# A change to a kernel

A Trainium2 kernel in raw Bass. Each change is traced through the code before it is run; then its result is given, and at the end why.

## The inputs

From the reference program:

~~~python
D_MODEL = 1024
BATCH = 1
SEQ = 256
DEPTH = 1
GRID_W = 64
MEM_LEN = 256
HG_HEADS = 8
HG_DIM = 128
HG_WIDTH = HG_HEADS * HG_DIM
HG_CHUNK = 64
NA_HEADS = 8
NA_DIM = 64
NA_WIDTH = NA_HEADS * NA_DIM
NA_KH = 8
NA_KW = 16
CA_HEADS = 4
CA_DIM = 128
CA_WIDTH = CA_HEADS * CA_DIM
N_BRANCH = 3
D_FF = 2816
CONV_W = 3
EPS = 1e-6
F_FLOOR = 1e-12
MASK_NEG = -1e30
IN_SIZES = (HG_WIDTH,) * 5 + (NA_WIDTH,) * 3 + (CA_WIDTH,) + (D_MODEL,) * N_BRANCH
IN_COLS = sum(IN_SIZES)
DEPTH_2 = 2
N_MIXERS = 2
N_RWKV_LAYERS = (DEPTH_2 + 1) // 2
N_GMLP_LAYERS = DEPTH_2 // 2
N_MEM = 256
RWKV_HEAD = 64
RWKV_HEADS = D_MODEL // RWKV_HEAD
LORA_DECAY = 64
LORA_AAA = 64
LORA_GATE = 160
GN_EPS = 64e-5
GMLP_CHUNK = 128
GMLP_WIDTH = 2 * D_MODEL
GMLP_GROUP_DIM = 128
GMLP_GROUPS = GMLP_WIDTH // GMLP_GROUP_DIM
XATTN_HEADS = 4
XATTN_HEAD_DIM = D_MODEL // XATTN_HEADS
RMS_EPS = 1e-6
_drawn_inputs = setup_inputs
def setup_inputs(seed=0):
    out = dict(first_inputs(seed))
    for name, value in second_inputs(seed + 1).items():
        if name != "x":
            out[name + "_2"] = value
    return out
def setup_inputs(seed=0):
    import zlib
    import numpy as np
    out = dict(_drawn_inputs(seed))
    spreads = {}
    factors = {'norm_mix': 3.487,
     'hg_gnorm': 4.847,
     'na_rpb': 3.557,
     'mem_norm': 8.0,
     'conv_b': 5.129,
     'mem_norm_2': 6.436,
     'xattn_norm_2': 8.0,
     'rwkv_w1_2': 4.467,
     'rwkv_w2_2': 4.595,
     'rwkv_k_k_2': 3.447,
     'rwkv_ln_b_2': 8.0,
     'gmlp_v_norm_2': 6.969,
     'ffn2_norm_2': 3.661,
     'gmlp_b_s_2': 2.883}
    for name, (base, spread) in spreads.items():
        noise = np.random.default_rng([zlib.crc32(name.encode()), seed]).standard_normal(out[name].shape)
        drawn = base * np.exp(spread * noise) if base else spread * noise
        out[name] = __import__('jax').numpy.asarray(drawn.astype(out[name].dtype))
    for name, factor in factors.items():
        out[name] = (out[name] * factor).astype(out[name].dtype)
    return out
~~~

## The kernel

This version passes the check below. Parts that the changes do not touch are left out, as marked.

~~~python
from contextlib import ExitStack
import numpy as np
import concourse.bass as bass
from concourse import mybir
F32 = mybir.dt.float32
F32R = mybir.dt.float32r
I32 = mybir.dt.int32
ALU = mybir.AluOpType
ACT = mybir.ActivationFunctionType
AX = mybir.AxisListType.X
P = 128
D = 1024
KT = D // P
T = 256
TB = T // P
FF = 2816
FIT = FF // 256
FP = KT * T
HG_H, HG_D = 8, 128
NA_H, NA_D, NA_COLS, NA_WIN = 8, 64, 64, 16
# ... lines 21 to 30 left out
BANKS = 4
# ... lines 32 to 62 left out
SEG, BLK = {}, {}
_seg = _blk = 0
for _name, _banks, _blocks in SEGMENTS:
    SEG[_name], BLK[_name] = _seg, _blk
    _seg += _banks
    _blk += _blocks
N_BLK = _blk
OPERAND = {n: i for i, n in enumerate(
    ["mem", "mix0", "hg", "merged", "ffn0", "ffn1", "rw0", "rw1", "rw2", "rw3", "rw4", "rw5", "lora", "rw_o", "mem2",
     "x0", "ffn2", "ffn3", "mix2", "gm0", "gm1", "x1", "ffn4"])}
# ... lines 73 to 84 stand in the diff
rw_t rw_t_sb rw_m rw_m_sb rw_lm rw_y rw_y_sb rw_z rw_z_sb rw_rhs rw_rhs_sb rw_u rw_u_sb rw_ds rw_s rw_yt
rw_yt_sb rw_mean rw_cent rw_sq rw_var rw_varsb rw_std rw_out gm_vnorm gm_vstd gm_vout gm_mask gm_mix gm_mixed
""".split()
class Bag:
    pass
class Link:
    def __init__(self, eng, sem):
        self.eng, self.sem, self.n, self.iv = eng, sem, 0, 0
    def __call__(self, ins):
        self.n += 1
        ins.then_inc(self.sem, 1)
        self.eng.wait_ge(self.sem, self.n + self.iv)
# ... lines 97 to 101 left out
def build(nc, a):
    ctx = ExitStack()
    with ctx:
# ... lines 105 to 114 left out
        t.h, (t.h_r,) = both("h")
        t.sq, (t.sq_r,) = both("sq")
        t.work, (t.work_r,) = both("work")
# ... lines 118 to 120 left out
        t.pages, t.page_r = both("pages", N_PAGES)
        t.page = [t.pages[:, i * FP:(i + 1) * FP] for i in range(N_PAGES)]
        t.const = sb("const", [P, N_CONST])
        t.param = sb("param", [P, N_PARAM])
        t.rstd = sb("rstd", [P, T])
# ... lines 126 to 129 left out
        t.ps = ctx.enter_context(nc.psum_tensor("ps", [P, 8, 512], F32))
# ... lines 131 to 134 left out
        def _(sp):
            load_program(sp, a, t, s)
        @block.tensor
        def _(pe):
            tensor_program(pe, t, s)
        @block.scalar
        def _(act):
            scalar_program(act, a, t, s)
        @block.vector
        def _(dve):
            vector_program(dve, t, s)
        @block.gpsimd
        def _(pool):
# ... lines 148 to 150 left out
def par(t, name, i=0, n=1):
    c = PCOL[name] + i
    return t.param[:, c:c + n]
def tiles(ap, n=KT):
    return ap.rearrange("p (n t) -> p n t", n=n)
def load_program(sp, a, t, s):
    def load(n, slot, first=False):
        if not first:
            sp.wait_ge(s["low_done"], n * 2 - 2)
        src = a.stream[n] if isinstance(n, int) else a.stream[bass.ds(n, 1)].rearrange("a p n -> p (a n)")
# ... lines 161 to 165 left out
        load(n, n, first=True)
    sp.dma_start(t.x[:], a.x_t).then_inc(s["x_in"], 16)
    for row in range(T // NA_COLS):
        part = slice(NA_COLS * (1 - row % 2), NA_COLS * (2 - row % 2))
        dst = t.page[14 + row // 2][part, :].rearrange("p (h r c) -> p h r c", h=NA_H, r=4)
# ... lines 171 to 178 left out
def tensor_program(pe, t, s):
    ps = t.ps
# ... lines 181 to 192 left out
    def up_block(n, bank, b, act, name=None):
        bank_free(n)
        for hf in range(2):
# ... lines 196 to 204 left out
            mm.then_inc(s["piece_done"], 1)
    def token_block(n, bank, b, act, name=None):
        bank_free(n)
        for hf in range(2):
# ... lines 209 to 216 left out
            mm.then_inc(s["piece_done"], 1)
    def half_project(seg, act):
        for n in range(4):
# ... lines 220 to 226 left out
            mm.then_inc(s["piece_done"], 1)
    def project(seg, act, first=0, n=4, groups=1, token=False, name=None):
        n0, b0 = SEG[seg] + first, BLK[seg] + first
        body = token_block if token else up_block
        if groups > 1:
            with pe.Fori(0, groups) as i:
                for k in range(n):
                    body(i * n + (n0 + k), (n0 + k) % BANKS, At(i * n + (b0 + k), b0 + k), act)
            return
        for k in range(n):
            body(n0 + k, (n0 + k) % BANKS, b0 + k, act, None if k else name)
    def operand_part(name, k):
        if name and k % 2 == 0:
            pe.wait_ge(s["op_low"], 4 * OPERAND[name] + (k // 2 + 1))
    def operand(name):
        pe.wait_ge(s["op_low"], 4 * (OPERAND[name] + 1))
    def norm_sum(name):
        for hf in range(2):
            pe.wait_ge(s["norm_part"], 2 * NORM[name] + hf + 1)
            mm = pe.matmul(ps[:, 4, 0:T], cst(t, "ones"), t.work[:, hf * T:(hf + 1) * T], start=hf == 0, stop=hf == 1)
# ... lines 247 to 253 stand in the diff
            hid = hidden_parts(t, buf)
            for k in range(2):
                w = piece(blk, k)
                for j in range(KT):
                    mm = split_mm(ps[:, 4 + j // 2, (j % 2) * T:(j % 2 + 1) * T], [x[:, j * P:(j + 1) * P] for x in w],
# ... lines 259 to 265 stand in the diff
            pe.matmul(ps[:, bank, :], t.zrow[:, :], t.zrow[:, 0:1].broadcast_to([P, 512]), start=True, stop=True,
                      skip_group_check=True)
        with pe.Fori(0, (FIT - 1) // 2) as i:
            for k in range(2):
                r = b + 2 + 3 * k
                for j in range(2):
                    m = n + 2 + 2 * k + j
                    up_block(i * 4 + m, m % BANKS, At(i * 6 + (r + j), r + j), norm_parts)
                down(i * 2 + k, At(i * 6 + (r + 2), r + 2), k)
        last = b + 3 * FIT - 1
        pe.wait_ge(s["hidden_ready"], (f + 1) * FIT)
        parts, hid = (piece(last, 0), piece(last, 1)), hidden_parts(t, 0)
        for j in range(KT):
            for k in range(2):
                mm = split_mm(ps[:, 4 + j // 2, (j % 2) * T:(j % 2 + 1) * T], [x[:, j * P:(j + 1) * P] for x in parts[k]],
                              [x[:, k * T:(k + 1) * T] for x in hid], start=False, stop=False)
            if j % 2:
                mm.then_inc(s["acc_done"], 1)
        pe.wait_ge(s["acc_done"], 4 * (f + 1))
        pe.sem_inc(s["piece_done"], 2)
    def attention(g0, heads, q, k, v, kcs, dcs, dst_rows, bias=None):
        def scores(g):
            h = g - g0
            if g >= 2:
                pe.wait_ge(s["att_exp"], g - 1)
# ... lines 291 to 297 left out
            mm.then_inc(s["att_scores"], 1)
        def turn(g):
            pe.wait_ge(s["att_prob"], g + 1)
# ... lines 301 to 320 left out
                scores(g + 1)
            turn(g)
            mix(g)
    pe.wait_ge(s["consts_in"], 32)
# ... lines 325 to 332 stand in the diff
    project("w_in", norm_parts, first=24, n=2, token=True)
    project("w_in", norm_parts, first=26, n=2)
    project("w_in", norm_parts, first=28, groups=3)
    half = FP // 2
    pe.wait_ge(s["u_evac"], SEG["w_in"] + 28)
# ... lines 338 to 386 left out
    for i, seg in enumerate(("rw_r", "rw_k", "rw_v")):
        project(seg, mix_parts(t, i), name=f"rw{i}")
# ... lines 389 to 392 left out
    first = [[x[k // 4][:, (k % 4) * 256:(k % 4) * 256 + 256] for k in range(KT)] for x in (wh, wl)]
    gate2 = piece(b + 1, 0)
    for bank, i, w in ((4, 3, [[x[:, 0:P] for x in y] for y in first]),
                       (5, 4, [[x[:, 0:P] for x in y] for y in first]),
                       (6, 5, [[x[:, P:] for x in y] for y in first]),
                       (7, 5, [[x[:, k * P:(k + 1) * P] for k in range(KT)] for x in gate2])):
# ... lines 399 to 434 left out
    for q in range(12):
        src = (t.page[9], t.page[5], t.page[6])[q // 4]
# ... lines 437 to 494 left out
    rhs, usb, st = t.page[5][:, 0:1024], t.page[5][:, 1024:], t.page[6][:, 0:1024]
    vt, bt, kt_ = t.page[1], t.page[2], t.page[4]
    def mat(base, c, e, b):
        page = base[c // 4]
# ... lines 499 to 503 left out
    for n_ in range(NCH):
# ... lines 505 to 520 left out
        pe.wait_ge(s["rw_rhs_sb"], 2 * (n_ + 1))
# ... lines 522 to 528 left out
        pe.wait_ge(s["rw_u_sb"], 2 * (n_ + 1))
# ... lines 530 to 548 left out
        pe.wait_ge(s["rw_yt_sb"], q + 1)
        pe.matmul(ps[:, q, :], cst(t, "head_ones"), t.page[8][:, q * 512:(q + 1) * 512],
                  start=True, stop=True).then_inc(s["rw_mean"], 1)
    for q in range(4):
# ... lines 553 to 566 stand in the diff
                  lambda h, c: t.page[14][:, (2 * h + c) * T:(2 * h + c + 1) * T],
                  lambda h, c, mb: t.page[15][:, mb * D + h * XA_D + c * P:mb * D + h * XA_D + (c + 1) * P],
                  2, 2, whole)
        for k in range(4):
            n = SEG[f"xo{i}"] + k
            bank_free(n)
            for hf in range(2):
# ... lines 574 to 583 left out
                mm.then_inc(s["piece_done"], 1)
# ... lines 585 to 623 left out
        self.number, self.first = number, first
# ... lines 625 to 661 left out
def norm_table(t, s):
    x, h, seg = t.x[:, :], t.h[:, :], SEG
    up = lambda n, f: (s["x_up"], 4 * f + 2, 2)
    rows = {
        "mem": (t.page[0], (s["mem_in"], 16, 0), ("mem_norm", 0), t.page[1]),
# ... lines 667 to 673 stand in the diff
        "ffn2": (x, (s["u_evac"], seg["xo0"] + 2, 2), ("ffn2_norm_2", 0), h),
        "ffn3": (x, (s["x_up"], 8 + 2, 2), ("ffn1_norm_2", 8), h),
        "mix2": (x, (s["x_up"], 12 + 2, 2), ("mix_norm_2", 8), h),
        "x1": (x, (s["u_evac"], seg["gm_o"] + 2, 2), ("xattn_norm_2", 8), h),
        "ffn4": (x, (s["u_evac"], seg["xo1"] + 2, 2), ("ffn2_norm_2", 8), h),
# ... lines 679 to 681 left out
def NORM_HIGH(t, name):
    return {"mem": t.page_r[2], "mem2": t.page_r[4]}.get(name, t.sq_r)
def NORM_LOW(t, name):
    return {"mem": t.page_r[1], "mem2": t.page_r[3]}.get(name, t.h_r)
def scalar_program(act, a, t, s):
    ps = t.ps
    norms = norm_table(t, s)
    f = act.activation
    def high(b):
# ... lines 691 to 694 left out
        act.wait_ge(s["raw_in"][b0 % 2], (b0 // 2 + 1) * 16 if isinstance(b, int) else b * 8 + (16 - b0 % 2 * 8))
        for hf in range(2):
            if not isinstance(b, int) or b0 >= 2:
                act.wait_ge(s["piece_done"], b * 2 + (hf - 3))
            f(t.wh[(2 * b0 + hf) % PIECE_SLOTS][:], t.raw[b0 % 2][:, hf * 1024:(hf + 1) * 1024],
              ACT.Copy).then_inc(s["high_done"], 1)
    def highs(seg, first=0, n=4):
        for k in range(n):
            high(BLK[seg] + first + k)
    def operand_high(name, src, dst, ready, width=512):
        for q in range(4):
# ... lines 706 to 726 stand in the diff
        if len(dst.shape) == 3:
            src = src.rearrange("p (b c) -> p b c", b=dst.shape[1])
        f(dst, src, func).then_inc(s["u_evac"], 1)
    def take_run(seg, page, first=0, n=4, func=ACT.Copy):
        for k in range(n):
            high(BLK[seg] + first + k)
            take(SEG[seg] + first + k, (SEG[seg] + first + k) % BANKS, BLK[seg] + first + k,
                 page[:, k * 512:(k + 1) * 512], func)
    def take_groups(seg, page0, first, groups, func=ACT.Copy):
        n0, b0 = SEG[seg] + first, BLK[seg] + first
# ... lines 737 to 742 left out
    def take_tokens(seg, region, width, first=0, n=4, func=ACT.Copy):
        for k in range(n):
            high(BLK[seg] + first + k)
            dst = region.rearrange("p (b c) -> p b c", b=TB)[:, :, k * 256:(k + 1) * 256]
            take(SEG[seg] + first + k, (SEG[seg] + first + k) % BANKS, BLK[seg] + first + k, dst, func)
    def attention(g0, heads, scale, cols, dst):
        def exp(g):
            buf, st = att_buf(t, g), (g % 2) * 8
            act.wait_ge(s["att_max"], g + 1)
            if g >= 2:
                act.wait_ge(s["att_turned"], g - 1)
            for qb in range(TB):
                src = ps[:, 4 + g % 2, qb * 256:(qb + 1) * 256]
                ins = f(buf[:, qb * 256:(qb + 1) * 256], src, ACT.Exp, bias=t.stat[:, st + 2 + qb:st + 3 + qb],
                        scale=scale, accum_out=t.stat[:, st + 4 + qb:st + 5 + qb])
            ins.then_inc(s["att_exp"], 1)
        exp(g0)
        for g in range(g0, g0 + heads):
# ... lines 761 to 765 left out
            f(att_turned(t, g), ps[:, 6, :], ACT.Copy).then_inc(s["att_turned_sb"], 1)
            act.wait_ge(s["att_out"], g + 1)
            out = dst(g - g0)
            rows = slice(out[0], out[1])
            f(out[2], ps[rows, 7, 0:cols], ACT.Copy).then_inc(s["att_high"], 1)
    act.wait_ge(s["consts_in"], 32)
# ... lines 772 to 782 stand in the diff
    take_tokens("w_in", t.page[6][:, 0:1024], 512, first=24, n=2)
    take_run("w_in", t.page[6][:, 1024:2048], first=26, n=2)
    act.wait_ge(s["u_evac"], SEG["w_in"] + 20)
    for src, dst in ((2, 11), (3, 12)):
        f(t.page[dst], t.page[src], ACT.Sigmoid).then_inc(s["hg_sig"], 1)
        f(t.page[src], t.page[src], ACT.Sigmoid, scale=-1.0).then_inc(s["hg_sig"], 1)
    take_groups("w_in", 7, 28, 3, ACT.Sigmoid)
    f(t.page[0], t.page[0], ACT.Silu).then_inc(s["hg_silu"], 1)
    f(t.page[4], t.page[4], ACT.Silu).then_inc(s["hg_silu"], 1)
# ... lines 792 to 807 left out
    for q in range(4):
        c = slice(q * 512, (q + 1) * 512)
        act.wait_ge(s["hg_av"], q + 1)
        f(t.page[5][:, c], ps[:, 4 + q, :], ACT.Copy, scale=HG_D ** -0.5).then_inc(s["hg_o"], 1)
        act.wait_ge(s["hg_o"], q + 1)
        f(t.page[6][:, c], t.page[5][:, c], ACT.Square).then_inc(s["hg_sq"], 1)
# ... lines 814 to 816 left out
    operand_high("hg", t.page[5], t.page_r[6], lambda q: act.wait_ge(s["hg_out"], q + 1))
    highs("hg_o")
    operand_high("merged", t.page[10], t.page_r[11], lambda q: act.wait_ge(s["merged"], q + 1))
    highs("w_out")
    def hidden_high(fi, st, k):
        act.wait_ge(s["hidden_made"], st + (fi * FIT + 1))
# ... lines 823 to 829 stand in the diff
        def two_steps(i, first=False):
            for k in range(2):
                r = b + 2 + 3 * k
                blk = [i * 6 + (r + j) if isinstance(i, int) else At(i * 6 + (r + j), r + j) for j in range(3)]
                step = (i * 2 + (1 + k), i * 4 + (2 + 2 * k), (1 + k) % 2, first and k == 0)
                high(blk[0])
                early(*step)
                high(blk[1])
                late(*step)
                high(blk[2])
        trips = (FIT - 1) // 2
        if fi == 0:
            two_steps(0, first=True)
        last = trips - 1 if fi == N_FFN - 1 else trips
        with act.Fori(int(fi == 0), last) as i:
            two_steps(i)
# ... lines 846 to 857 stand in the diff
            col = tile + (j % 2 + FF // P * (j // 2))
            if isinstance(col, int):
# ... lines 860 to 866 stand in the diff
        f(t.page[k][:, 0:512], t.page[k][:, 0:512], ACT.Gelu_apprx_tanh).then_inc(s["gelu_ready"], 1)
        hidden_high(0, st, k)
    assert SEG["ffn0"] % 2 == 0
    ffn(0, "ffn0", lambda *step: None, conv_middle)
# ... lines 871 to 883 stand in the diff
        if isinstance(step, int):
            operand_high(f"rw{step}", t.page[1 + step], t.page_r[10 + step],
                         lambda q: act.wait_ge(s["rw_mix"], 4 * step + q + 1))
        else:
            k = int(step[1:])
            high(BLK["rw_r"] + k)
            take(None, (SEG["rw_r"] + k) % BANKS, BLK["rw_r"] + k,
                 t.pages[:, 7 * FP + k * 512:7 * FP + (k + 1) * 512])
    highs("lora", n=1)
    act.wait_ge(s["piece_done"], 2 * BLK["lora"] + 3)
# ... lines 894 to 896 left out
    for j in range(2):
        ins = f(t.work[:, (2 + j) * T:(3 + j) * T], ps[:, 6 + j, 0:T], ACT.Sigmoid)
    ins.then_inc(s["lora_mid"], 1)
    act.wait_ge(s["lora_mid"], 1)
    operand_high("lora", t.work[:, 0:1024], t.sq_r[:, 0:1024], lambda q: None, 256)
    for which, name in ((0, "rwkv_w0_2"), (1, "rwkv_a0_2")):
        if which:
            act.wait_ge(s["piece_done"], 2 * BLK["lora"] + 4)
        else:
            act.wait_ge(s["lora_mm"], 1)
        for j in range(KT):
            ins = f(t.page[11 + which][:, j * T:(j + 1) * T], ps[:, 4 + j // 2, (j % 2) * T:(j % 2 + 1) * T],
                    ACT.Sigmoid, bias=par(t, name, j))
        ins.then_inc(s["lora_out"], 1)
    highs("lora", 1, 2)
    act.wait_ge(s["piece_done"], 2 * BLK["lora"] + 6)
    f(t.page[13][:, 0:1024].rearrange("p (a b) -> p a b", a=2), ps[:, 4:6, :], ACT.Copy)
    f(t.page[13][:, 1024:].rearrange("p (a b) -> p a b", a=2), ps[:, 6:8, :], ACT.Copy).then_inc(s["lora_out"], 1)
    for q in range(4):
        c = slice(q * 512, (q + 1) * 512)
        act.wait_ge(s["rw_kk"], q + 1)
        f(t.sq[:, c], t.page[1][:, c], ACT.Square).then_inc(s["rw_kk2"], 1)
# ... lines 919 to 924 left out
    f(t.page[3], t.page[3], ACT.Exp, scale=-RATE).then_inc(s["rw_exp"], 1)
    f(t.page[4], t.page[2], ACT.Exp, scale=RATE).then_inc(s["rw_exp"], 1)
    f(t.page[10], t.page[2], ACT.Exp, scale=-RATE).then_inc(s["rw_exp"], 1)
    for q in range(12):
        dst = (t.page[1], t.page[2], t.page[4])[q // 4]
        b, half = q % 4 // 2, q % 2
        act.wait_ge(s["rw_t"], q + 1)
        f(dst[:, b * D + half * 512:b * D + (half + 1) * 512], ps[:, 4 + q % 4, :], ACT.Copy).then_inc(s["rw_t_sb"], 1)
    for c0 in range(0, KT, 2):
        for lv in range(len(LEVELS) - 1):
            for c in (c0, c0 + 1):
                act.wait_ge(s["rw_y"], inv_at(c, lv) + 1)
                f(inv_buf(t, c).y, ps[:, 4 + 2 * (c % 2), :], ACT.Copy).then_inc(s["rw_y_sb"], 1)
    for n_ in range(NCH):
        po = slice(CH * (n_ % 2), CH * (n_ % 2 + 1))
        act.wait_ge(s["rw_rhs"], n_ + 1)
        f(t.page[5][po, 512:1024], ps[po, 1, :], ACT.Copy, scale=-1.0).then_inc(s["rw_rhs_sb"], 1)
        act.wait_ge(s["rw_u"], n_ + 1)
        f(t.page[5][po, 1536:2048], ps[po, 3, :], ACT.Copy).then_inc(s["rw_u_sb"], 1)
# ... lines 944 to 948 left out
    for q in range(4):
        f(t.page[8][:, q * 512:(q + 1) * 512], ps[:, 4 + q, :], ACT.Copy).then_inc(s["rw_yt_sb"], 1)
    for q in range(4):
        c = slice(q * 512, (q + 1) * 512)
        act.wait_ge(s["rw_cent"], q + 1)
        f(t.sq[:, c], t.page[8][:, c], ACT.Square).then_inc(s["rw_sq"], 1)
    for q in range(4):
        c = slice(q * 512, (q + 1) * 512)
# ... lines 957 to 976 stand in the diff
    v2 = t.pages[:, 2 * FP:4 * FP].rearrange("p (b c) -> p b c", b=TB)
    with act.Fori(0, 2) as i:
        for k in range(4):
            b = At(i * 4 + (BLK["gm_v"] + k), BLK["gm_v"] + k)
            high(b)
            take(None, (SEG["gm_v"] + k) % BANKS, b, v2[:, :, bass.ds(i * 1024 + k * 256, 256)], ACT.Gelu_apprx_tanh)
    act.wait_ge(s["u_evac"], SEG["gm_v"] + 8)
    for b in range(TB):
        ins = f((t.sq, t.work)[b][:, :], t.page[2 + b], ACT.Square, accum_out=t.stat[:, 16 + b:17 + b])
    ins.then_inc(s["gm_vnorm"], 1)
    act.wait_ge(s["gm_vvar"], 1)
    f(t.stat[:, 18:20], t.stat[:, 18:20], ACT.Sqrt).then_inc(s["gm_vstd"], 1)
    for page in range(2):
        operand_high(f"gm{page}", t.page[7 + page], t.page_r[10 + page],
# ... lines 991 to 1000 stand in the diff
    ps = t.ps
    norms = norm_table(t, s)
    link = Link(dve, s["dve_chain"])
    ts, tt, stt = dve.tensor_scalar, dve.tensor_tensor, dve.scalar_tensor_tensor
    def low(b):
        b0 = block0(b) + AHEAD
        if isinstance(b, int) and b0 >= N_BLK:
            return
        b = b + AHEAD
        for hf in range(2):
            i = (2 * b0 + hf) % PIECE_SLOTS
            dve.wait_ge(s["high_done"], b * 2 + (hf + 1))
            tt(t.wl[i][:], t.raw[b0 % 2][:, hf * 1024:(hf + 1) * 1024], t.wh[i][:].bitcast(F32),
               ALU.subtract).then_inc(s["low_done"], 1)
    def lows(seg, first=0, n=4):
        for k in range(n):
            low(BLK[seg] + first + k)
    def low_groups(seg, first, groups):
        with dve.Fori(0, groups) as i:
            for k in range(4):
                low(At(i * 4 + (BLK[seg] + first + k), BLK[seg] + first + k))
    def operand_low(name, src, high, dst, width=512):
        for q in range(4):
# ... lines 1024 to 1054 stand in the diff
            dve.wait_ge(s["acc_done"], 4 * f_ + q + 1)
            stt(t.x[:, c], ps[:, 4 + q, :], scale, t.x[:, c], ALU.mult, ALU.add).then_inc(s["x_up"], 1)
    def attention(g0, heads, scale, cols, dst):
        def pre(g):
            st = (g % 2) * 8
            src = ps[:, 4 + g % 2, :].rearrange("p (b m) -> p b m", b=TB)
            dve.wait_ge(s["att_scores"], g + 1)
            link(dve.tensor_reduce(t.stat[:, st:st + 2], src, AX, ALU.max))
            ts(t.stat[:, st + 2:st + 4], t.stat[:, st:st + 2], -scale, None,
               ALU.mult).then_inc(s["att_max"], 1)
        def low_out(g):
            lo, hi, high_, low_ = dst(g - g0)
            dve.wait_ge(s["att_high"], g + 1)
            tt(low_, ps[lo:hi, 7, 0:cols], high_.bitcast(F32), ALU.subtract).then_inc(s["att_low"], 1)
        pre(g0)
        for g in range(g0, g0 + heads):
            if g + 1 < g0 + heads:
                pre(g + 1)
            st, buf = (g % 2) * 8, att_buf(t, g)
            dve.wait_ge(s["att_exp"], g + 1)
            link(dve.reciprocal(t.stat[:, st + 6:st + 8], t.stat[:, st + 4:st + 6]))
            for qb in range(TB):
                c = slice(qb * 256, (qb + 1) * 256)
                ins = ts(buf[:, c], buf[:, c], t.stat[:, st + 6 + qb:st + 7 + qb], None, ALU.mult)
            ins.then_inc(s["att_prob"], 1)
# ... lines 1080 to 1085 left out
    logits = par(t, "hg_lb_logits", 0, 16)
    tt(t.lb[:, 0:16], logits, logits, ALU.subtract).then_inc(s["lb_zero"], 1)
    norm("mem")
    dve.wait_ge(s["lb_exp"], 1)
    link(dve.reciprocal(t.lb[:, 32:48], t.lb[:, 16:32]))
    link(tt(t.lb[:, 16:32], t.lb[:, 16:32], t.lb[:, 32:48], ALU.mult))
# ... lines 1092 to 1099 stand in the diff
    for d in range(2):
        dve.wait_ge(s["hg_sig"], 2 * d + 1)
        fp = t.page[11 + d]
        for h in range(HG_H):
            c = slice(h * T, (h + 1) * T)
            ins = ts(fp[:, c], fp[:, c], t.lb[:, 16 + 8 * d + h:17 + 8 * d + h], t.lb[:, 8 * d + h:8 * d + h + 1],
# ... lines 1106 to 1110 left out
        for h in range(HG_H):
            c = slice(h * T, (h + 1) * T)
            ins = ts(kp[:, c], kp[:, c], t.lb[:, 16 + 8 * d + h:17 + 8 * d + h], None, ALU.mult)
# ... lines 1114 to 1116 left out
    for d in range(2):
        dve.wait_ge(s["hg_log"], d + 1)
        for h in range(HG_H):
# ... lines 1120 to 1122 left out
            ins = dve.tensor_tensor_scan(c, reset, c, 0.0, ALU.mult, ALU.add)
# ... lines 1124 to 1132 left out
    for seg, gate in (("na_o", 8), ("ca_o", 9)):
        for k in range(4):
# ... lines 1135 to 1138 left out
            dve.wait_ge(s["piece_done"], 2 * BLK[seg] + k + 1)
            dst = t.page[10] if seg == "na_o" else t.work
# ... lines 1141 to 1196 left out
    def keep(i):
        level, hh = HG_STEPS[i]
        half = slice(hh * 1024, (hh + 1) * 1024)
        bank = 4 + 2 * (i % 2)
        dve.wait_ge(s["hg_sc"], i + 1)
        if level in (64, 128):
            dst = t.page[14 if level == 64 else 15][:, half]
            dve.tensor_copy(dst.rearrange("p (a c) -> p a c", a=2), ps[:, bank:bank + 2, :]).then_inc(s["hg_kept"], 1)
        else:
            mask = cst(t, "ident" if level == "same" else f"pair{level}").bitcast(I32)
            dve.copy_predicated(t.page[14][:, half].rearrange("p (n c) -> p n c", n=8),
                                mask.unsqueeze(1).broadcast_to([P, 8, P]),
                                ps[:, bank:bank + 2, :].rearrange("p a (n c) -> p (a n) c", c=P)).then_inc(s["hg_kept"], 1)
# ... lines 1210 to 1231 left out
    for k in range(4):
# ... lines 1233 to 1235 left out
        dve.wait_ge(s["piece_done"], 2 * (BLK["hg_o"] + k) + 2)
        tt(t.work[:, c], ps[:, n % BANKS, :], t.page[7][:, c], ALU.mult).then_inc(s["u_evac"], 1)
        dve.wait_ge(s["u_evac"], n + 1)
        tt(t.page[10][:, c], t.page[10][:, c], t.work[:, c], ALU.add).then_inc(s["merged"], 1)
    operand_low("merged", t.page[10], t.page_r[11], t.page_r[10])
    residual("w_out")
    def hidden(fi, st, k, make):
        if not isinstance(st, int) or st >= 2:
            dve.wait_ge(s["piece_done"], st * 6 + (2 * BLK[f"ffn{fi}"] - 2))
        make(t.work[:, k * 512:(k + 1) * 512])
# ... lines 1246 to 1254 stand in the diff
            for k in range(2):
# ... lines 1256 to 1261 stand in the diff
        trips = (FIT - 1) // 2
        two_steps(0)
        last = trips - 1 if fi == N_FFN - 1 else trips
        with dve.Fori(0, last - 1) as i:
            link.loop(i, 2 * links)
            two_steps_from(i, two_steps)
        link.end(last - 1)
        if last < trips:
            two_steps(last)
# ... lines 1271 to 1314 stand in the diff
    link(dve.memset(t.work[64:P, 0:T], 0.0))
    dve.memset(t.work[0:64, T:2 * T], 0.0).then_inc(s["inner_zero"], 1)
    for step in RW_ORDER:
        if not isinstance(step, int):
            low(BLK["rw_r"] + int(step[1:]))
            continue
        mu = (0, 2, 3, 1, 4, 5)[step]
        for k in range(KT):
            c = slice(k * T, (k + 1) * T)
            ins = stt(t.page[1 + step][:, c], t.page[0][:, c], par(t, "rwkv_mu_2", 8 * mu + k), t.h[:, c],
                      ALU.mult, ALU.add)
            if k % 2:
                ins.then_inc(s["rw_mix"], 1)
# ... lines 1328 to 1332 left out
    dve.wait_ge(s["u_evac"], SEG["rw_o"])
    for k in range(KT):
        c = slice(k * T, (k + 1) * T)
        ins = ts(t.page[1][:, c], t.page[8][:, c], par(t, "rwkv_k_k_2", k), None, ALU.mult)
        if k % 2:
            ins.then_inc(s["rw_kk"], 1)
# ... lines 1339 to 1350 left out
    for k in range(KT):
        c = slice(k * T, (k + 1) * T)
        ins = stt(t.work[:, c], t.page[7][:, c], par(t, "rwkv_r_k_2", k), t.page[8][:, c], ALU.mult, ALU.mult)
    ins.then_inc(s["rw_bonus_in"], 1)
    for k in range(KT):
        c = slice(k * T, (k + 1) * T)
        ins = dve.tensor_tensor_scan(t.page[2][:, c], reset, t.page[11][:, c], 0.0, ALU.mult, ALU.add)
# ... lines 1358 to 1360 left out
    for q in range(4):
        c = slice(q * 512, (q + 1) * 512)
        dve.wait_ge(s["rw_bonus_sum"], q + 1)
        ins = tt(t.page[0][:, c], ps[:, q, :], t.page[9][:, c], ALU.mult)
# ... lines 1365 to 1374 left out
    def matrices(q, j):
        bank = 2 * (q % 2)
# ... lines 1377 to 1396 left out
    for c0 in range(0, KT, 2):
        chunk_matrices(c0)
        chunk_matrices(c0 + 1)
        for lv in range(len(LEVELS) - 1):
            for c in (c0, c0 + 1):
# ... lines 1402 to 1405 left out
                tt(xt, xt, ps[:, 5 + 2 * (c % 2), :], ALU.subtract).then_inc(s["rw_z_sb"], 1)
# ... lines 1407 to 1409 left out
    for n_ in range(NCH):
        po = slice(CH * (n_ % 2), CH * (n_ % 2 + 1))
        dve.wait_ge(s["rw_rhs"], n_ + 1)
        ts(t.page[5][po, 0:512], ps[po, 0, :], -1.0, None, ALU.mult).then_inc(s["rw_rhs_sb"], 1)
        dve.wait_ge(s["rw_u"], n_ + 1)
# ... lines 1415 to 1417 left out
        dve.wait_ge(s["rw_ds"], n_ + 1)
# ... lines 1419 to 1424 left out
    for q in range(4):
        c = slice(q * 512, (q + 1) * 512)
        dve.wait_ge(s["rw_mean"], q + 1)
        stt(t.page[8][:, c], ps[:, q, :], -1.0 / RW_D, t.page[8][:, c], ALU.mult, ALU.add).then_inc(s["rw_cent"], 1)
# ... lines 1429 to 1433 left out
    for q in range(4):
        c = slice(q * 512, (q + 1) * 512)
        dve.wait_ge(s["rw_std"], q + 1)
        link(tt(t.page[8][:, c], t.page[8][:, c], t.page[2][:, c], ALU.mult))
        for k in (2 * q, 2 * q + 1):
            ck = slice(k * T, (k + 1) * T)
            ins = ts(t.page[8][:, ck], t.page[8][:, ck], par(t, "rwkv_ln_w_2", k), par(t, "rwkv_ln_b_2", k),
                     ALU.mult, ALU.add)
        link(ins)
# ... lines 1443 to 1462 stand in the diff
    cols = lambda ap: ap.rearrange("p (g c) -> p g c", g=GM_G)
    tt(cols(t.page[4]), cols(t.page[9]), cst(t, "causal").unsqueeze(1).broadcast_to([P, GM_G, P]),
       ALU.mult).then_inc(s["gm_mask"], 1)
    low_groups("gm_u", 0, 2)
# ... lines 1467 to 1471 left out
    for b in range(TB):
        ins = stt(t.page[2 + b], t.page[2 + b], t.stat[:, 18 + b:19 + b], t.page[6], ALU.mult, ALU.mult)
    ins.then_inc(s["gm_vout"], 1)
    for q in range(8):
# ... lines 1476 to 1478 left out
        ins = tt(tmp.rearrange("p (g b c) -> p g b c", g=2, b=2),
# ... lines 1480 to 1484 left out
    for page in range(2):
        operand_low(f"gm{page}", t.page[7 + page], t.page_r[10 + page], t.page_r[7 + page])
    for q in range(4):
        c = slice(q * 512, (q + 1) * 512)
        lows("gm_o", 2 * q, 2)
# ... lines 1490 to 1496 stand in the diff
    pool.memset(t.zrow[:], 0.0).then_inc(s["zero_row"], 1)
    pool.wait_ge(s["consts_in"], 32)
    pool.wait_ge(s["bias_in"], 16 * 4 * NA_H)
    for page in (14, 15):
        table = t.page[page].rearrange("p (n c) -> p n c", c=NA_COLS)
        window = t.const[:, C_WINDOW:C_WINDOW + NA_COLS].unsqueeze(1).broadcast_to([P, 32, NA_COLS])
        pool.tensor_tensor(table, table, window, ALU.add).then_inc(s["pool_chain"], 1)
        pool.wait_ge(s["pool_chain"], page - 13)
# ... lines 1505 to 1584 left out
    for name, _, n in SEGMENTS:
# ... lines 1586 to 1620 left out
~~~

## The check

Each version is built for the chip and then run in the instruction-level simulator with its race detector on. The run must end, and the outputs must be finite and agree with the reference within bounds. A version can fail by a data race, a semaphore race, a deadlock, NaN or inf, wrong values, a read of memory that it has not written, or a refusal by the build. The simulator fills memory that was never written with NaN and refuses most reads of bytes that still belong to an earlier tile.

## Change 1, to the kernel above

~~~diff
--- before.py
+++ after.py
@@ -73,12 +73,14 @@
 RW_ORDER = [0, 1, "b0", "b1", 2, "b2", "b3", 3, "b4", "b5", 4, "b6", "b7", 5, "b8", "b9", "b10", "b11"]
 NORM = {n: i for i, n in enumerate(
     ["mem", "mix0", "ffn0", "fin0", "ffn1", "mix1", "mem2", "x0", "ffn2", "ffn3", "mix2", "x1", "ffn4", "fin2"])}
+LATE = ("ffn0", "ffn1", "x0", "ffn2", "ffn3", "x1", "ffn4")
+PLAIN = {n: i for i, n in enumerate(n for n in NORM if n not in LATE)}
 XUP = {n: i for i, n in enumerate(
     ["w_out", "ffn0", "ffn1", "rw_o", "xo0", "ffn2", "ffn3", "gm_o", "xo1", "ffn4"])}
 SEM_NAMES = """
 consts_in x_in mem_in mem2_in bias_in rows_in out_done piece_done high_done low_done op_high op_low u_evac
 att_low zero_row inner_zero hidden_made hidden_high att_high norm_sq norm_part acc_done norm_sum norm_var norm_std norm_out x_up
-gate_ready hidden_ready conv_mid gelu_ready dve_chain pool_chain att_scores att_max att_exp att_prob
+gate_ready gate_scaled conv_scaled hidden_ready conv_mid gelu_ready dve_chain pool_chain att_scores att_max att_exp att_prob
 att_turned att_turned_sb att_out lb_zero lb_exp bias_ready conv_done hg_sig hg_silu hg_floor hg_log rw_kk
 rw_zero lora_mm gm_vvar hg_expo hg_exp hg_gh hg_sc hg_kept hg_av hg_o hg_sq hg_var hg_varsb hg_std hg_out
 merged lora_mid lora_out rw_mix rw_act rw_kk2 rw_kksum rw_kkvar rw_bonus_in rw_bonus_sum rw_cum rw_exp rw_dec
@@ -247,7 +249,6 @@
         mm.then_inc(s["norm_sum"], 1)
     norm_parts = (t.sq_r, t.h_r)
     def ffn(f, seg, name):
-        norm_sum(name)
         n, b = SEG[seg], BLK[seg]
         def down(step, blk, buf):
             pe.wait_ge(s["hidden_ready"], step + (f * FIT + 1))
@@ -259,7 +260,9 @@
                                   [x[:, k * T:(k + 1) * T] for x in hid], start=False, stop=False)
                 mm.then_inc(s["piece_done"], 1)
         up_block(n, n % BANKS, b, norm_parts, name)
+        norm_sum(name)
         up_block(n + 1, (n + 1) % BANKS, b + 1, norm_parts)
+        pe.wait_ge(s["norm_var"], NORM[name] + 1)
         if f == 0:
             pe.wait_ge(s["zero_row"], 1)
         for bank in range(4, 8):
@@ -325,8 +328,8 @@
     norm_sum("mem")
     mem_parts = (t.page_r[2], t.page_r[1])
     project("mem_k", mem_parts, n=2, name="mem")
+    norm_sum("mix0")
     project("mem_v", mem_parts, n=2, token=True)
-    norm_sum("mix0")
     project("w_in", norm_parts, name="mix0")
     project("w_in", norm_parts, first=4, token=True)
     project("w_in", norm_parts, first=8, groups=4)
@@ -553,14 +556,16 @@
         pe.wait_ge(s["rw_sq"], q + 1)
         pe.matmul(ps[:, q, :], cst(t, "head_ones"), t.sq[:, q * 512:(q + 1) * 512],
                   start=True, stop=True).then_inc(s["rw_var"], 1)
-    project("rw_o", (t.page_r[10], t.page_r[7]), name="rw_o")
+    project("rw_o", (t.page_r[10], t.page_r[7]), n=2, name="rw_o")
     norm_sum("mem2")
+    project("rw_o", (t.page_r[10], t.page_r[7]), first=2, n=2)
     mem_parts = (t.page_r[4], t.page_r[3])
     project("mem2_k", mem_parts, name="mem2")
     project("mem2_v", mem_parts, token=True)
     def memory_attention(i, name):
+        project(f"xq{i}", norm_parts, n=1, name=name)
         norm_sum(name)
-        project(f"xq{i}", norm_parts, name=name)
+        project(f"xq{i}", norm_parts, first=1, n=3)
         pe.wait_ge(s["u_evac"], SEG[f"xq{i}"] + 4)
         attention(NA_H + CA_H + XA_H * i, XA_H,
                   lambda h, c: t.page[0][:, (2 * h + c) * T:(2 * h + c + 1) * T],
@@ -667,7 +672,7 @@
         "mix0": (x, (s["x_in"], 16, 0), ("norm_mix", 0), h),
         "ffn0": (x, (s["u_evac"], seg["w_out"] + 2, 2), ("norm_ffn", 0), h),
         "fin0": (x, (s["x_up"], 2, 2), ("norm_final", 0), x),
-        "ffn1": (x, (s["norm_out"], KT * NORM["fin0"] + 4, 4), ("ffn1_norm_2", 0), h),
+        "ffn1": (x, (s["norm_out"], KT * PLAIN["fin0"] + 4, 4), ("ffn1_norm_2", 0), h),
         "mix1": (x, (s["x_up"], 4 + 2, 2), ("mix_norm_2", 0), h),
         "mem2": (t.page[3], (s["mem2_in"], 16, 0), ("mem_norm_2", 0), t.page[3]),
         "x0": (x, (s["u_evac"], seg["rw_o"] + 2, 2), ("xattn_norm_2", 0), h),
@@ -706,21 +711,33 @@
             c = slice(q * width, (q + 1) * width)
             ready(q)
             f(dst[:, c], src[:, c], ACT.Copy).then_inc(s["op_high"], 1)
-    def norm_ready(name):
-        return lambda q: act.wait_ge(s["norm_out"], KT * NORM[name] + 2 * (q + 1))
-    def norm(name):
+    def norm_squares(name, dst):
         i = NORM[name]
         src, (sem, first, step), _, _ = norms[name]
         if i:
             act.wait_ge(s["norm_part"], 2 * i)
         for hf in range(2):
             act.wait_ge(sem, first + step * hf)
-            f(t.sq[:, hf * 1024:(hf + 1) * 1024], src[:, hf * 1024:(hf + 1) * 1024], ACT.Square).then_inc(s["norm_sq"], 1)
-        act.wait_ge(s["norm_var"], i + 1)
+            c = slice(hf * 1024, (hf + 1) * 1024)
+            f(dst[:, c], src[:, c], ACT.Square).then_inc(s["norm_sq"], 1)
+    def norm_root(name):
+        act.wait_ge(s["norm_var"], NORM[name] + 1)
         f(t.rstd[:], t.rstd[:], ACT.Sqrt).then_inc(s["norm_std"], 1)
-        if name in OPERAND:
-            dst, out = norms[name][3], NORM_HIGH(t, name)
-            operand_high(name, dst, out, norm_ready(name))
+        if name in OPERAND and name not in LATE:
+            operand_high(name, norms[name][3], NORM_HIGH(t, name),
+                         lambda q: act.wait_ge(s["norm_out"], KT * PLAIN[name] + 2 * (q + 1)))
+    def norm(name):
+        norm_squares(name, t.sq)
+        norm_root(name)
+    def late_norm(name):
+        src, (sem, first, step), gain, _ = norms[name]
+        for q in range(4):
+            act.wait_ge(sem, first + step // 2 * (q - 1))
+            for k in (2 * q, 2 * q + 1):
+                c = slice(k * T, (k + 1) * T)
+                ins = f(t.sq_r[:, c], src[:, c], ACT.Copy, scale=par(t, gain[0], gain[1] + k))
+            ins.then_inc(s["op_high"], 1)
+        norm_squares(name, t.page[12])
     def take(n, bank, b, dst, func=ACT.Copy):
         act.wait_ge(s["piece_done"], b * 2 + 2)
         src = ps[:, bank, :]
@@ -772,11 +789,12 @@
     for b in range(-AHEAD, 0):
         high(b)
     norm("mem")
+    norm_squares("mix0", t.sq)
     act.wait_ge(s["lb_zero"], 1)
     f(t.lb[:, 16:32], t.lb[:, 0:16], ACT.Exp).then_inc(s["lb_exp"], 1)
     take_run("mem_k", t.page[10], n=2)
+    norm_root("mix0")
     take_tokens("mem_v", t.page[10][:, 1024:2048], 512, n=2)
-    norm("mix0")
     take_run("w_in", t.page[0])
     take_tokens("w_in", t.page[1], D, first=4)
     take_groups("w_in", 2, 8, 4)
@@ -823,7 +841,9 @@
         f(hidden_parts(t, k)[0], t.work[:, k * 512:(k + 1) * 512], ACT.Copy).then_inc(s["hidden_high"], 1)
     def ffn(fi, seg, early, late):
         b = BLK[seg]
+        late_norm(seg)
         high(b)
+        norm_root(seg)
         early(0, 0, 0, True)
         high(b + 1)
         late(0, 0, 0, True)
@@ -846,12 +866,9 @@
         if last < trips:
             two_steps(last)
         high(b + 3 * FIT - 1)
-    norm("ffn0")
     cw, cb = PCOL["conv_w"] + 44, PCOL["conv_b"]
     def conv_middle(st, tile, k, first):
-        bank = (SEG["ffn0"] + 2 * k) % BANKS
-        act.wait_ge(s["piece_done"], 2 * BLK["ffn0"] + 4 if isinstance(st, int) and st == 0
-                    else st * 6 + (2 * BLK["ffn0"] + 2))
+        act.wait_ge(s["conv_scaled"], st + 1)
         if not first:
             act.wait_ge(s["hidden_made"], st - 1)
         for j in range(4):
@@ -860,7 +877,7 @@
                 w, bias = t.param[:, cw + col:cw + col + 1], t.param[:, cb + col:cb + col + 1]
             else:
                 w, bias = t.param[:, bass.ds(col + cw, 1)], t.param[:, bass.ds(col + cb, 1)]
-            ins = f(t.page[k][:, j * T:(j + 1) * T], ps[:, bank + j // 2, (j % 2) * T:(j % 2 + 1) * T],
+            ins = f(t.page[k][:, j * T:(j + 1) * T], t.page[13][:, k * 1024 + j * T:k * 1024 + (j + 1) * T],
                     ACT.Identity, scale=w, bias=bias)
         ins.then_inc(s["conv_mid"], 1)
         act.wait_ge(s["conv_done"], st + 1)
@@ -871,13 +888,10 @@
     norm("fin0")
     def swiglu(fi, seg):
         def gate(st, tile, k, first):
-            act.wait_ge(s["piece_done"], 2 * BLK[seg] + 2 if isinstance(st, int) and st == 0
-                        else st * 6 + 2 * BLK[seg])
-            act.wait_ge(s["u_evac"], st * 2 + (SEG[seg] - 2))
-            f(t.work[:, 1024 + k * 512:1536 + k * 512], ps[:, (SEG[seg] + 2 * k) % BANKS, :],
-              ACT.Silu).then_inc(s["gate_ready"], 1)
+            act.wait_ge(s["gate_scaled"], st + ((fi - 1) * FIT + 1))
+            gate_ = t.work[:, 1024 + k * 512:1536 + k * 512]
+            f(gate_, gate_, ACT.Silu).then_inc(s["gate_ready"], 1)
         ffn(fi, seg, gate, lambda st, tile, k, first: hidden_high(fi, st, k))
-    norm("ffn1")
     swiglu(1, "ffn1")
     norm("mix1")
     for step in RW_ORDER:
@@ -957,20 +971,22 @@
         act.wait_ge(s["rw_varsb"], q + 1)
         f(t.page[2][:, c], t.page[2][:, c], ACT.Sqrt).then_inc(s["rw_std"], 1)
     operand_high("rw_o", t.page[7], t.page_r[10], lambda q: act.wait_ge(s["rw_out"], q + 1))
-    highs("rw_o")
-    norm("mem2")
+    norm_squares("mem2", t.sq)
+    highs("rw_o", n=2)
+    norm_root("mem2")
+    highs("rw_o", 2, 2)
     take_run("mem2_k", t.page[14])
     take_tokens("mem2_v", t.page[15], D)
     def memory_attention(i):
-        norm(f"x{i}")
-        take_run(f"xq{i}", t.page[0])
+        late_norm(f"x{i}")
+        highs(f"xq{i}", n=1)
+        norm_root(f"x{i}")
+        highs(f"xq{i}", 1, 3)
         attention(NA_H + CA_H + XA_H * i, XA_H, XA_D ** -0.5, 2 * T,
                   lambda h: (0, P, t.page_r[2][:, h * 512:(h + 1) * 512]))
         highs(f"xo{i}")
     memory_attention(0)
-    norm("ffn2")
     swiglu(2, "ffn2")
-    norm("ffn3")
     swiglu(3, "ffn3")
     norm("mix2")
     take_groups("gm_u", 0, 0, 2, ACT.Gelu_apprx_tanh)
@@ -991,10 +1007,9 @@
                      lambda q: act.wait_ge(s["gm_mixed"], 4 * page + q + 1))
     highs("gm_o", n=8)
     memory_attention(1)
-    norm("ffn4")
     swiglu(4, "ffn4")
     norm("fin2")
-    act.wait_ge(s["norm_out"], KT * len(NORM))
+    act.wait_ge(s["norm_out"], KT * len(PLAIN))
     act.dma_start(a.out, t.h[:, :]).then_inc(s["out_done"], 16)
     act.wait_ge(s["out_done"], 16)
 def vector_program(dve, t, s):
@@ -1024,31 +1039,49 @@
             c = slice(q * width, (q + 1) * width)
             dve.wait_ge(s["op_high"], 4 * OPERAND[name] + q + 1)
             tt(dst[:, c], src[:, c], high[:, c].bitcast(F32), ALU.subtract).then_inc(s["op_low"], 1)
-    def norm(name):
-        i = NORM[name]
-        src, _, gain, dst = norms[name]
+    def norm_parts(name, squares):
         for hf in range(2):
-            dve.wait_ge(s["norm_sq"], 2 * i + hf + 1)
+            dve.wait_ge(s["norm_sq"], 2 * NORM[name] + hf + 1)
             dve.tensor_reduce(t.work[:, hf * T:(hf + 1) * T],
-                              t.sq[:, hf * 1024:(hf + 1) * 1024].rearrange("p (k t) -> p t k", k=4), AX,
+                              squares[:, hf * 1024:(hf + 1) * 1024].rearrange("p (k t) -> p t k", k=4), AX,
                               ALU.add).then_inc(s["norm_part"], 1)
-        dve.wait_ge(s["norm_sum"], i + 1)
+    def norm_variance(name):
+        dve.wait_ge(s["norm_sum"], NORM[name] + 1)
         link(ts(t.rstd[:], ps[:, 4, 0:T], 1.0 / D, EPS, ALU.mult, ALU.add))
         dve.reciprocal(t.rstd[:], t.rstd[:]).then_inc(s["norm_var"], 1)
-        dve.wait_ge(s["norm_std"], i + 1)
+    def norm_scale(name):
+        norm_variance(name)
+        src, _, gain, dst = norms[name]
+        dve.wait_ge(s["norm_std"], NORM[name] + 1)
         for k in range(KT):
             c = slice(k * T, (k + 1) * T)
             stt(dst[:, c], src[:, c], par(t, gain[0], gain[1] + k), t.rstd[:],
                 ALU.mult, ALU.mult).then_inc(s["norm_out"], 1)
         if name in OPERAND:
             operand_low(name, dst, NORM_HIGH(t, name), NORM_LOW(t, name))
-    def residual(seg):
-        for k in range(4):
-            n = SEG[seg] + k
+    def norm(name):
+        norm_parts(name, t.sq)
+        norm_scale(name)
+    def late_norm(name):
+        src, _, gain, _ = norms[name]
+        for q in range(4):
+            dve.wait_ge(s["op_high"], 4 * OPERAND[name] + q + 1)
+            for k in (2 * q, 2 * q + 1):
+                c = slice(k * T, (k + 1) * T)
+                ins = stt(t.h_r[:, c], src[:, c], par(t, gain[0], gain[1] + k), t.sq_r[:, c].bitcast(F32),
+                          ALU.mult, ALU.subtract)
+            ins.then_inc(s["op_low"], 1)
+        norm_parts(name, t.page[12])
+    def scaled(out, in_, n):
+        return tt(out.rearrange("p (n t) -> p n t", n=n), in_,
+                  t.rstd[:, :].unsqueeze(1).broadcast_to([P, n, T]), ALU.mult)
+    def residual(seg, first=0, n=4):
+        for k in range(first, first + n):
+            n_ = SEG[seg] + k
             low(BLK[seg] + k)
             dve.wait_ge(s["piece_done"], 2 * (BLK[seg] + k) + 2)
             c = slice(k * 512, (k + 1) * 512)
-            tt(t.x[:, c], ps[:, n % BANKS, :], t.x[:, c], ALU.add).then_inc(s["u_evac"], 1)
+            tt(t.x[:, c], ps[:, n_ % BANKS, :], t.x[:, c], ALU.add).then_inc(s["u_evac"], 1)
     def ffn_residual(f_, scale):
         for q in range(4):
             c = slice(q * 512, (q + 1) * 512)
@@ -1092,8 +1125,10 @@
     link(tt(t.lb[:, 0:16], t.lb[:, 16:32], t.lb[:, 16:32], ALU.subtract))
     link(ts(t.lb[:, 0:16], t.lb[:, 0:16], 0.0, 1.0, ALU.max, ALU.min))
     link(ts(t.lb[:, 16:32], t.lb[:, 0:16], -1.0, 1.0, ALU.mult, ALU.add))
-    lows("mem_k", n=4)
-    norm("mix0")
+    norm_parts("mix0", t.sq)
+    lows("mem_k", n=2)
+    norm_scale("mix0")
+    lows("mem_k", 2, 2)
     lows("w_in", n=8)
     low_groups("w_in", 8, 4)
     lows("w_in", 24, 4)
@@ -1246,9 +1281,13 @@
         dve.wait_ge(s["hidden_high"], st + (fi * FIT + 1))
         high_, low_ = hidden_parts(t, k)
         tt(low_, t.work[:, k * 512:(k + 1) * 512], high_.bitcast(F32), ALU.subtract).then_inc(s["hidden_ready"], 1)
-    def ffn(fi, seg, step, links):
+    def ffn(fi, seg, early, step, links):
         b = BLK[seg]
+        late_norm(seg)
         low(b)
+        norm_variance(seg)
+        dve.wait_ge(s["norm_std"], NORM[seg] + 1)
+        early(0, 0)
         low(b + 1)
         step(0, 0, 0)
         def two_steps(i):
@@ -1256,6 +1295,7 @@
                 r = b + 2 + 3 * k
                 blk = [i * 6 + (r + j) if isinstance(i, int) else At(i * 6 + (r + j), r + j) for j in range(3)]
                 low(blk[0])
+                early(i * 2 + (1 + k), (1 + k) % 2)
                 low(blk[1])
                 step(i * 2 + (1 + k), i * 4 + (2 + 2 * k), (1 + k) % 2)
                 low(blk[2])
@@ -1271,44 +1311,55 @@
         low(b + 3 * FIT - 1)
     def two_steps_from(i, two_steps):
         two_steps(i + 1)
-    norm("ffn0")
     def conv_step(st, tile, k):
         bank = (SEG["ffn0"] + 2 * k) % BANKS
+        u4 = t.page[13][:, k * 1024:(k + 1) * 1024]
+        dve.wait_ge(s["piece_done"], 2 * BLK["ffn0"] + 4 if isinstance(st, int) and st == 0
+                    else st * 6 + (2 * BLK["ffn0"] + 2))
+        for j in range(2):
+            ins = scaled(u4[:, j * 512:(j + 1) * 512], ps[:, bank + j, :].rearrange("p (n t) -> p n t", n=2), 2)
+            ins.then_inc(s["u_evac"], 1)
+        dve.wait_ge(s["u_evac"], st * 2 + (SEG["ffn0"] + 2))
+        dve.sem_inc(s["conv_scaled"], 1)
         dve.wait_ge(s["conv_mid"], st + 1)
         for tap in (0, 2):
             for j in range(4):
                 col = tile + (j % 2 + FF // P * (j // 2)) + (PCOL["conv_w"] + 44 * tap)
                 w = t.param[:, col:col + 1] if isinstance(col, int) else t.param[:, bass.ds(col, 1)]
-                u = ps[:, bank + j // 2, (j % 2) * T:(j % 2 + 1) * T]
+                u = u4[:, j * T:(j + 1) * T]
                 c = t.page[k][:, j * T:(j + 1) * T]
                 o, i_ = (c[:, 1:T], u[:, 0:T - 1]) if tap == 0 else (c[:, 0:T - 1], u[:, 1:T])
                 ins = stt(o, i_, w, o, ALU.mult, ALU.add)
             link(ins)
         dve.sem_inc(s["conv_done"], 1)
-        dve.sem_inc(s["u_evac"], 2)
         dve.wait_ge(s["gelu_ready"], st + 1)
         hidden(0, st, k, lambda out: tt(out, t.page[k][:, 0:512], t.page[k][:, 512:1024],
                                         ALU.mult).then_inc(s["hidden_made"], 1))
-    ffn(0, "ffn0", conv_step, 2)
+    ffn(0, "ffn0", lambda st, k: None, conv_step, 2)
     ffn_residual(0, 1.0)
     norm("fin0")
     def swiglu(fi, seg):
         n0, b = SEG[seg], BLK[seg]
+        def gate_scale(st, k):
+            dve.wait_ge(s["piece_done"], 2 * b + 2 if isinstance(st, int) and st == 0
+                        else st * 6 + 2 * b)
+            scaled(t.work[:, 1024 + k * 512:1536 + k * 512],
+                   ps[:, (n0 + 2 * k) % BANKS, :].rearrange("p (n t) -> p n t", n=2), 2).then_inc(s["gate_scaled"], 1)
         def step(st, tile, k):
+            gate = t.work[:, 1024 + k * 512:1536 + k * 512]
+            dve.wait_ge(s["gate_ready"], st + ((fi - 1) * FIT + 1))
+            link(scaled(gate, gate.rearrange("p (n t) -> p n t", n=2), 2))
             def make(out):
-                dve.wait_ge(s["gate_ready"], st + ((fi - 1) * FIT + 1))
                 dve.wait_ge(s["piece_done"], 2 * b + 4 if isinstance(st, int) and st == 0 else st * 6 + (2 * b + 2))
-                tt(out, ps[:, (n0 + 2 * k + 1) % BANKS, :], t.work[:, 1024 + k * 512:1536 + k * 512],
-                   ALU.mult).then_inc(s["hidden_made"], 1)
+                tt(out, ps[:, (n0 + 2 * k + 1) % BANKS, :], gate, ALU.mult).then_inc(s["hidden_made"], 1)
                 dve.wait_ge(s["hidden_made"], st + (fi * FIT + 1))
                 dve.sem_inc(s["u_evac"], 2)
             hidden(fi, st, k, make)
-        ffn(fi, seg, step, 0)
+        ffn(fi, seg, gate_scale, step, 1)
         ffn_residual(fi, 0.5)
-    norm("ffn1")
     swiglu(1, "ffn1")
     norm("mix1")
-    dve.wait_ge(s["norm_out"], KT * (NORM["mix1"] + 1))
+    dve.wait_ge(s["norm_out"], KT * (PLAIN["mix1"] + 1))
     h3, d3 = tiles(t.h[:, :]), tiles(t.page[0])
     tt(d3[:, :, 1:T], h3[:, :, 0:T - 1], h3[:, :, 1:T], ALU.subtract)
     link(ts(d3[:, :, 0:1], h3[:, :, 0:1], -1.0, None, ALU.mult))
@@ -1443,20 +1494,29 @@
         link(tt(t.page[8][:, c], t.page[8][:, c], t.page[0][:, c], ALU.add))
         tt(t.page[7][:, c], t.page[8][:, c], t.page[13][:, c], ALU.mult).then_inc(s["rw_out"], 1)
     operand_low("rw_o", t.page[7], t.page_r[10], t.page_r[7])
-    residual("rw_o")
-    norm("mem2")
+    norm_parts("mem2", t.sq)
+    residual("rw_o", 0, 2)
+    norm_scale("mem2")
+    residual("rw_o", 2, 2)
     lows("mem2_k")
     lows("mem2_v")
     def memory_attention(i):
-        norm(f"x{i}")
-        lows(f"xq{i}")
+        late_norm(f"x{i}")
+        lows(f"xq{i}", n=1)
+        norm_variance(f"x{i}")
+        dve.wait_ge(s["norm_std"], NORM[f"x{i}"] + 1)
+        for k in range(4):
+            if k:
+                low(BLK[f"xq{i}"] + k)
+            dve.wait_ge(s["piece_done"], 2 * (BLK[f"xq{i}"] + k) + 2)
+            scaled(t.page[0][:, k * 512:(k + 1) * 512],
+                   ps[:, (SEG[f"xq{i}"] + k) % BANKS, :].rearrange("p (n t) -> p n t", n=2),
+                   2).then_inc(s["u_evac"], 1)
         attention(NA_H + CA_H + XA_H * i, XA_H, XA_D ** -0.5, 512,
                   lambda h: (0, P, t.page_r[2][:, h * 512:(h + 1) * 512], t.page_r[1][:, h * 512:(h + 1) * 512]))
         residual(f"xo{i}")
     memory_attention(0)
-    norm("ffn2")
     swiglu(2, "ffn2")
-    norm("ffn3")
     swiglu(3, "ffn3")
     norm("mix2")
     dve.wait_ge(s["rows_in"], 48)
@@ -1490,7 +1550,6 @@
         dve.wait_ge(s["piece_done"], 2 * (BLK["gm_o"] + 2 * q) + 4)
         tt(t.x[:, c], ps[:, (SEG["gm_o"] + q) % BANKS, :], t.x[:, c], ALU.add).then_inc(s["u_evac"], 1)
     memory_attention(1)
-    norm("ffn4")
     swiglu(4, "ffn4")
     norm("fin2")
 def pool_program(pool, t, s):
~~~

### Trace

1. The diff, hunk by hunk:
   - Names: `LATE`, `PLAIN`, semaphores `gate_scaled` and `conv_scaled`.
   - PE `ffn`: `norm_sum` moves after the first `up_block`, and a `norm_var` wait precedes the zeroing of banks 4-7.
   - PE: `norm_sum("mix0")` goes ahead of `mem_v`; `rw_o` is split 2+2 around `norm_sum("mem2")`; `xq` is split 1+3.
   - Table: `ffn1` counts `norm_out` by `PLAIN`.
   - ACT: `norm` splits into `norm_squares` and `norm_root`; `late_norm` writes `t.sq_r` and page 12; gate and conv read SBUF copies; `take_run` of `xq` goes.
   - DVE: the matching split; `late_norm` writes `t.h_r`; `scaled` multiplies by `t.rstd`; conv input goes to page 13; `xq` goes to page 0; swiglu gains one link.

2. Plain counts. `PLAIN` is mem 0, mix0 1, fin0 2, mix1 3, mem2 4, mix2 5, fin2 6. Only `norm_scale` increments `norm_out`, 8 each. `ffn1` has first 8*2+4=20, step 4. Late waits are 20+2*(q-1): 18, 20, 22, 24, which is two slices per quarter. The last wait is 56=8*7. The counts agree.

3. Late waits on other semaphores. For ffn0, `first + step // 2 * (q - 1)` gives w_out+1..+4, one per residual quarter. For ffn3 it gives 9..12, the x_up values of ffn2. Each `Copy` reads a finished quarter of `t.x`.

4. Does the early write of `t.sq_r` overtake a reader? For ffn3 the first write needs x_up 9, hence acc_done 9. That increment follows every up_block of ffn2 on PE, whose matmuls complete in program order. For ffn1 the `norm_out` wait follows `norm_parts` of fin0. For ffn2, xo0 follows all xq0 blocks. `t.h_r` is written by DVE after the same waits and after op_high.

5. Page 12. `norm_squares` waits `norm_part` 2*i before overwriting it, so the previous late squares are consumed. Earlier printed users, such as the hg page 12 and the lora page 12, lie behind w_out and rw_o. Where `hidden_parts` and `att_buf` live is left out; so is any use of page 13 by them.

6. Operand rules. `Copy` with a `[P,1]` scale: the Trainium skill's activation-table page allows scale as a per-partition pointer whichever function is read. DVE `stt` takes two SBUF tensors at partition 0. `scaled` takes one PSUM input and `t.rstd`, within the one-PSUM-input limit.

7. mix0 order. ACT: norm mem, squares mix0 (norm_part>=2), lb_exp, mem_k takes, root. DVE: lb chain, parts mix0, lows 0-1, `norm_scale` waiting norm_sum 2. PE reaches that sum after mem_k, which needs only earlier operands and lows. No cycle shows. Bank 4 was last read by the mem variance, which precedes norm_part 4 on DVE. PE reads `t.work` for mem before norm_sum 1, which DVE awaited.

8. ffn start. PE: up n, norm_sum, up n+1, wait norm_var. DVE: late_norm, low(b), variance, norm_std, early. ACT: late_norm, high(b), root. Each wait is fed by something earlier on the other queue. Bank 4 is read by the variance `ts`, linked before the reciprocal that raises norm_var, so zeroing follows the read.

9. Swiglu steps. Step 0: `gate_scale` waits 2b+2, ACT waits gate_scaled (fi-1)*11+1, DVE waits gate_ready. Step 1 waits 6+2b: blocks b, b+1, b+2 make six pieces. Step 10 waits 60+2b, the first piece pair of block b+29. The gate becomes silu(u·r)·r, and the product with v gives v·r; the scale is complete. The removed u_evac wait on ACT guarded the gate slot. Its writer is now DVE, the same queue as its last reader two steps earlier, whose `hidden_made` DVE awaits. Links: one per step, two per trip, matching `2 * links`.

10. Conv. Two `scaled` results raise u_evac to SEG+2 at step 0; DVE awaits `st*2+SEG+2`, then raises conv_scaled. Banks are finished at that point, since taps read page 13. Slot k is rewritten at st+2, after DVE awaited conv_mid and linked its own taps. Page k is guarded by `hidden_made, st - 1`. Scaling precedes weight and bias, as needed.

11. xq. Attention's bank 4 scores follow `u_evac, xq+4`; the four increments now come from DVE after `norm_variance`, so the sum in bank 4 is read first. `t.rstd` holds until the next variance. Earlier ACT takes of mem2_v precede op_high of x0, so the two engines' increments stay ordered there.

12. mem2. DVE now completes `operand_low` for mem2 inside `norm_scale`, before `residual("rw_o", 2, 2)`. Can ACT's take of mem2_k 0 raise u_evac before DVE's rw_o 2? Block mem2_k 0 is rw_o+4. AHEAD is left out; with two blocks ahead (four piece slots), its lows come from `low(rw_o+2)`, issued just before the rw_o 2 add. These two increments are then not ordered with each other.

13. Does a wait get misled? With the usual threshold, mem2_k 2 needs rw_o+3. PE has by then consumed the lows of mem2_k 1, from `low(rw_o+3)`, behind the rw_o 2 add on DVE. For mem2_k 3, needing rw_o+4, it has consumed lows from `low(mem2_k)`, behind the rw_o 3 add. So each bank is free whichever increment came first. A strict detector could still object to two engines raising one count. `bank_free` is also left out.

14. mem2 squares now precede `highs("rw_o")`. `t.sq` was last read by the variance matmuls, which lead through rw_varsb to ACT. Page 3's DMA and its trigger are left out, so whether `mem2_in` can arrive this early is not visible.

15. Weighing: no printed line gives a certain fault. The riskiest access is the mixed u_evac counting around rw_o and mem2_k, closed for data by the low_done look-ahead. The next risk is page 12 and 13 occupancy, unseen. A pass is forecast, with a semaphore race as the main alternative.

Verdict before the run: it passes the check (chance of passing: 60 in 100).

### Result

The version passed the check.

## Why change 1 passed

A near version deadlocked:

~~~text
DeadlockException: Deadlock detected!
simulate(): machine quiescent with 72 timeline(s) still parked — deadlock:
  core 0 I-10952: parked on SemWait { wait: SyncWait { sync_type: semaphore, id: 169, ant_name: Some("rw_mix"), wait_mode: sem_ge_imm, wait_value: Some(1), wait_reg: None }, receive_overhead_ns: 8 }
  core 0 I-13929: parked on SemWait { wait: SyncWait { sync_type: semaphore, id: 125, ant_name: Some("norm_out"), wait_mode: sem_ge_imm, wait_value: Some(48), wait_reg: None }, receive_overhead_ns: 7 }
[cut]
~~~

From that version to this one:

~~~diff
--- before.py
+++ after.py
@@ -1360,5 +1360,5 @@
     swiglu(1, "ffn1")
     norm("mix1")
-    dve.wait_ge(s["norm_out"], KT * (NORM["mix1"] + 1))
+    dve.wait_ge(s["norm_out"], KT * (PLAIN["mix1"] + 1))
     h3, d3 = tiles(t.h[:, :]), tiles(t.page[0])
     tt(d3[:, :, 1:T], h3[:, :, 0:T - 1], h3[:, :, 1:T], ALU.subtract)
~~~

The easiest place to break was the renumbering of `norm_out`. Before the change every norm raised it 8 times, so a wait could count by `NORM`. Now only `norm_scale` raises it, and the names in `LATE` never reach that function. By the time DVE leaves `norm("mix1")`, four norms have counted: mem, mix0, fin0 and mix1, 32 in all.

The line that keeps this right is `dve.wait_ge(s["norm_out"], KT * (PLAIN["mix1"] + 1))`, which asks for 8*(3+1)=32. The near version kept `NORM["mix1"]`, index 5, and asked for 48. Only mem2 (40) and mix2 (48) could lift the count that far, and both are later on DVE's own queue, behind the wait.

The message shows this pair: one instruction parked on `norm_out` at 48, very likely that DVE wait, and one on `rw_mix` at 1, very likely ACT's `operand_high` for rw0. DVE raises `rw_mix` only after the wait. The deciding rule comes from the code: a wait must ask for a count that increments not behind it can reach. In the passing kernel before this change, the same line with `NORM` was right, because mix1 was the sixth norm in order and all six had counted by that wait (8*6=48).

On a chip. No chip run of this version is shown, and a pass in the simulator leaves that open.

The trace in hindsight. The forecast was right. Step 2 decided most of it: it derived the `PLAIN` order, noted that only `norm_scale` raises `norm_out`, and recounted the ffn1 waits (18, 20, 22, 24) and the final 56. It did not write out the DVE wait after mix1, 8*4=32, where the near version hung. 

Steps 12 and 13 rested on a guessed AHEAD of two and on `bank_free`, which is left out; the run settles that the detector does not object to the `u_evac` increments around rw_o and mem2_k. Steps 5 and 14 rested on left-out users of pages 12 and 13 and the `mem2_in` trigger; the run passed with them.

To carry over. When a change stops some stages from incrementing a shared semaphore, recompute every wait on it, on each engine, from the increments that can come before it, including lone waits far from the renumbered helper.
